# Transformer block stack: feed-forwards, latent attention, state-space scan and grouped attention

A Trainium2 kernel in raw Bass, and a series of changes to it. Each change is traced through the code, then its result is given.

The kernel keeps the hidden state `h` resident in SBUF as 8 blocks of 128 rows by 768 columns and runs four gated feed-forwards, two attention layers and a state-space layer over it. The sync queue streams weight blocks into a ring of four slots; for the feed-forwards ScalarE and VectorE split each block into `w_hi` and `w_lo`, and `three_products` forms each product from three matmuls per PSUM column range. The 4096 PSUM columns are mostly used as four pairs of banks, `pair(p)`, or as single banks, `bank(b)`. VectorE adds each gated output block to `h` in `dve_residual` and builds the modulation vectors in `dve_mod` from small matmuls that `pe_mod` issues. Counting semaphores such as `w_used`, `o_res`, `m_mm` and `mod_done` order the engines, and also order dependent instructions on one engine.

## The inputs

The reference program's inputs, by name, type and shape:

~~~text
x: float32 [1, 512, 1024]
c: float32 [1, 1024]
ctx: float32 [1, 256, 1024]
c_ctx: float32 [1024]
w_mod: float32 [2, 1024, 9216]
b_mod: float32 [2, 9216]
w_ff1_in: float32 [2, 1024, 5632]
w_ff1_out: float32 [2, 2816, 1024]
w_ff2_in: float32 [2, 1024, 5632]
w_ff2_out: float32 [2, 2816, 1024]
w_in_e: float32 [1, 1024, 3296]
conv_w: float32 [1, 5, 1536]
conv_b: float32 [1, 1536]
dt_bias: float32 [1, 2, 16]
a_log: float32 [1, 2, 16]
d_skip: float32 [1, 16]
ssd_norm: float32 [1, 1024]
mla_qa_norm: float32 [1, 384]
w_qb: float32 [1, 384, 1536]
mla_kv_norm: float32 [1, 256]
w_kvb: float32 [1, 256, 2048]
mla_qn_norm: float32 [1, 128]
mla_qr_norm: float32 [1, 64]
mla_kn_norm: float32 [1, 128]
mla_kr_norm: float32 [1, 64]
w_out_e: float32 [1, 2048, 1024]
w_in_o: float32 [1, 1024, 1536]
gqa_q_norm: float32 [1, 64]
gqa_k_norm: float32 [1, 64]
sink: float32 [1, 16]
w_out_o: float32 [1, 1024, 1024]
~~~

## The kernel

This version passes the check below. Parts that the changes do not touch are left out, as marked.

~~~python
from contextlib import ExitStack
import numpy as np
import concourse.bass as bass
from concourse import mybir
F32 = mybir.dt.float32
F32R = mybir.dt.float32r
ACT = mybir.ActivationFunctionType
ALU = mybir.AluOpType
AX = mybir.AxisListType.X
P = 128
D = 1024
DB = D // P
SEQ, CTX = 512, 256
T = SEQ + CTX
GRID_W = 64
FFN = 2816
FB = FFN // P
EPS = 1e-6
NT = T // P
SEGS = ((0, SEQ, 0), (SEQ, T, 1))
Z0, XBC0, DT0, QA0, CKV0, KR0 = 0, 1024, 2560, 2592, 2976, 3232
HEADS, SP = 16, 64
MH, DN, DR, DV = 8, 128, 64, 128
QH, KVH, HD = 16, 4, 64
PART = (8, 8, 6)
RING = 4
SLOT = 8 * P
C_ID, C_ONE, C_BLK, C_UF, C_UB, C_TF, C_TB, C_MP, C_MN, C_SW, C_COS, C_SIN = (
    0, 128, 256, 384, 512, 640, 768, 896, 1024, 1152, 1280, 1792)
C_ALL = 2304
NEG = -1.0e30
VA_MOD, VA_C, VA_CC, VA_N = 0, 72, 80, 88
VB_MOD, VB_SSD, VB_QA, VB_KV, VB_QN, VB_KN, VB_QR, VB_KR, VB_GQ, VB_GK, VB_CB, VB_N = (
    0, 72, 80, 83, 85, 86, 87, 88, 89, 90, 91, 103)
VC_N = 60
# ... lines 36 to 64 left out
def head_norm_items():
# ... lines 66 to 77 left out
    for i in range(8):
        items.append(dict(kind="gq", i=i, start=True, stop=True, rope=True, t=SEQ))
    norms = ropes = 0
    for it in items:
# ... lines 82 to 86 left out
def build(nc, a, out):
    items, n_even = head_norm_items()
    norms_to = lambda m: sum(x["stop"] for x in items[:m])
    ropes_to = lambda m: sum(x["rope"] for x in items[:m])
    with ExitStack() as ctx:
        def sb(name, cols):
            return ctx.enter_context(nc.sbuf_tensor(name, [P, cols], F32))
        def sem(name):
            return ctx.enter_context(nc.semaphore(name))
        ps = ctx.enter_context(nc.psum_tensor("ps", [P, 4096], F32))
        def pair(p, n=T):
            return ps[:, 1024 * p:1024 * p + n]
        def bank(b, c0=0, c1=512):
            return ps[:, 512 * b + c0:512 * b + c1]
        h_sb = sb("h_sb", DB * T)
        arena = -(-nc.sbuf_base // 32) * 32
        def at(name, first, cols, dt=F32):
            return nc.alloc_sbuf_tensor_at(name, [P, cols], dt, offset=arena + 4 * first)
        u_sb = at("u_sb", 0, 8 * T)
        big = at("big", 8 * T, 22 * T)
        mix = at("mix", 30 * T, 21 * T)
        u_hi, u_lo = at("u_hi", 0, 8 * T, F32R), at("u_lo", 8 * T, 8 * T, F32R)
        hid_hi, hid_lo = at("hid_hi", 16 * T, PART[0] * T, F32R), at("hid_lo", 24 * T, PART[0] * T, F32R)
        hid_f = at("hid_f", 32 * T, 2 * T)
        m_first = at("m_first", 20 * T, 8 * D)
        m_in = at("m_in", 34 * T, 2 * D)
        m_sum = at("m_sum", 37 * T, 6 * D)
        w_hi, w_lo = (at(n, 51 * T - 4 * SLOT + 2 * SLOT * i, 2 * SLOT, F32R) for i, n in enumerate(("w_hi", "w_lo")))
        sb("stretch", (arena - nc.sbuf_base) // 4 + 51 * T)
        ring = sb("ring", RING * SLOT)
# ... lines 117 to 125 left out
        u = u_sb[:, :].rearrange("p (b t) -> p b t", t=T)
        u_hi, u_lo, hid_hi, hid_lo, hid_f = (
            x[:, :].rearrange("p (b t) -> p b t", t=T) for x in (u_hi, u_lo, hid_hi, hid_lo, hid_f))
        def c_(at, n=P):
            return cst[:, at:at + n]
# ... lines 131 to 157 left out
        PADC = T + 6
# ... lines 159 to 211 left out
        def slot(s, k, m=P):
            return ring[:, s * SLOT:s * SLOT + k * m].rearrange("p (k m) -> p k m", m=m)
        class Filler:
            def __init__(self, sp):
                self.sp, self.n = sp, 0
# ... lines 217 to 230 left out
            def __init__(self, eng):
                self.eng, self.n, self.landed = eng, 0, [0] * RING
            def get(self, i=None, per=0, c=0, parts=1):
                s = (self.n + c) % RING
                if i is None:
                    self.landed[s] += parts
                    self.n += 1
                    self.eng.wait_ge(w_full[s], 16 * self.landed[s])
                else:
                    self.eng.wait_ge(w_full[s], i * (16 * per // RING) + 16 * (self.landed[s] + c // RING + 1))
                return s
            def passed(self, count):
                for _ in range(count):
                    self.landed[self.n % RING] += 1
                    self.n += 1
            def passed_items(self, m0, m1):
                for it in items[m0:m1]:
                    self.landed[self.n % RING] += 2 if it["kind"] in ("qr", "gq") else 1
                    self.n += 1
            def passed_v(self, parts):
                for _ in range(2):
                    self.landed[self.n % RING] += parts
                    self.n += 1
        def block(w, k0, k, c0, m=P):
            return lambda s: [(slot(s, k, m), w[:, k0:k0 + k, bass.ds(c0, m)])]
        OUT = [(w_oute, 8, 8, T, 1, qn), (w_oute, 0, 8, T, 1, xs), (w_outo, 0, 8, SEQ, 4, go)]
        FF_NORM = [0, 2, 3, 5]
        FF_T = [T, T, T, SEQ]
        PARTS = range(len(PART))
# ... lines 260 to 262 left out
        R_MLA, R_SSD, R_GQA = 0, 1, 2
        R_FF = lambda i_f, part: 3 + len(PART) * i_f + part
        RUN = ([R_FF(0, x) for x in PARTS] + [R_MLA, R_SSD] + [R_FF(1, x) for x in PARTS]
               + [R_FF(2, x) for x in PARTS] + [R_GQA] + [R_FF(3, x) for x in PARTS])
        RES = {r: DB * i for i, r in enumerate(RUN)}
        MODS = {(0, 0): [(0, 2), (1, 1), (1, 0)], (0, 1): [(1, 2), (2, 1), (2, 0)], (0, 2): [(2, 2)],
                (1, 0): [(3, 1), (3, 0), (3, 2)], (1, 1): [(4, 1), (4, 0), (4, 2)],
                (2, 0): [(5, 1), (5, 0), (5, 2)]}
        JOBS = [(0, 1), (0, 0)] + [x for key in sorted(MODS) for x in MODS[key]]
        JOB = {x: i for i, x in enumerate(JOBS)}
# ... lines 273 to 280 left out
        def sync_out(f, r):
            w, k0, nk = OUT[r][:3]
            with f.sp.Fori(1, DB // RING + 1) as i:
                for dd in range(-RING, 0):
                    f.put(block(w, k0, nk, i * (RING * P) + dd * P), i, RING, dd)
            f.n += DB
        BASE, SPLIT = {}, {}
        n_ = m_ = 0
        def ff_names(i_f):
            return [x for part in PARTS for x in (("ffi", i_f, part), ("out", R_FF(i_f, part)))]
# ... lines 291 to 302 left out
        CHUNK = {}
        for name in BASE:
            if name[0] == "ffi":
                CHUNK |= {SPLIT[name] + c: BASE[name] + c for c in range(2 * PART[name[2]])}
            elif name[0] == "out" and name[1] >= 3:
                CHUNK |= {SPLIT[name] + c: BASE[name] + c for c in range(DB)}
        FH = {(i_f, part): FB * i_f + sum(PART[:part]) for i_f in range(4) for part in PARTS}
        def act_split(act, s, m, cols, i=None, per=0):
            act.copy(w_hi[:, (m % 2) * SLOT:(m % 2) * SLOT + cols], ring[:, s * SLOT:s * SLOT + cols]).then_inc(w_split_hi, 1)
        def dve_split(dve, s, m, cols, i=None, per=0):
            s = CHUNK[m] % RING
            if i is None:
                dve.wait_ge(w_split_hi, m + 1)
            else:
                dve.wait_ge(w_split_hi, i * per + (m + 1))
            b = (m % 2) * SLOT
            dve.tensor_tensor(w_lo[:, b:b + cols], ring[:, s * SLOT:s * SLOT + cols], w_hi[:, b:b + cols],
                              ALU.subtract).then_inc(w_split_lo, 1)
        def three_products(pe, p, m, k, hi, lo, t, start, stop):
            wh, wl = (w[:, (m % 2) * SLOT + P * k:(m % 2) * SLOT + P * k + P] for w in (w_hi, w_lo))
            cs = [(c0, min(t, c0 + 512)) for c0 in range(0, t, 512)]
            for n, (w, x) in enumerate(((wh, hi), (wh, lo), (wl, hi))):
                for c0, c1 in cs:
                    mm = pe.matmul(pair(p)[:, c0:c1], w, x[:, c0:c1], start=start and n == 0, stop=stop and n == 2)
            return mm
        def mod_group(g):
            return mod[:, 48 * g:48 * g + 48].rearrange("p (q d s) -> p q d s", q=3, d=8)
        def bmod(g):
            v = va if g < 3 else vb
            return v[:, g % 3 * 24:g % 3 * 24 + 24].rearrange("p (q d) -> p q d", q=3)
        NORM_T = [T, T, T, T, T, SEQ]
        NORM_AFTER = [None, R_FF(0, 2), R_SSD, R_FF(1, 2), R_FF(2, 2), R_GQA]
        def h_ready(eng, n, d):
            if n == 0:
                eng.wait_ge(h_loaded, d + 1)
            else:
                eng.wait_ge(o_res, RES[NORM_AFTER[n]] + d + 1)
        def act_rstd(act, n, ar=None):
            t = NORM_T[n]
            for d in range(DB):
                if ar is not None and d >= DB - 2:
                    act_early(act, ar, FF_NORM.index(n), d - DB + 2)
                h_ready(act, n, d)
                if n or d >= 2:
                    if 8 * n + d - 1 > 0:
                        act.wait_ge(n_ss, 8 * n + d - 1)
                act.activation(sqn[:, d % 2, :t], h[:, d, :t], ACT.Square).then_inc(n_sq, 1)
            act.wait_ge(n_ss, 8 * n + 8)
            if n == 0:
                act.wait_ge(eps_set, 1)
            act.activation(rsn[:, :t], pair(3, t), ACT.Ln, bias=eps, scale=1.0 / D).then_inc(n_ln, 1)
            act.wait_ge(n_ln, n + 1)
            act.activation(rsn[:, :t], rsn[:, :t], ACT.Exp, scale=-0.5).then_inc(n_rs, 1)
        def act_norm(act, n, ar=None):
            act_rstd(act, n, ar)
            act_shift(act, n)
        def act_shift(act, n):
            t = NORM_T[n]
            for d in range(DB):
                act.wait_ge(n_t, 8 * n + d + 1)
                src, dst = (hid_f[:, d % 2], u_hi[:, d]) if n in FF_NORM else (u[:, d], u[:, d])
                for t0, t1, s in SEGS:
                    if t0 < t:
                        x = act.activation(dst[:, t0:t1], src[:, t0:t1], ACT.Identity,
                                           bias=mod_group(n)[:, 0, d, s:s + 1])
                x.then_inc(n_u, 1)
# ... lines 369 to 378 left out
        def dve_norm(dve, n):
            t = NORM_T[n]
            if n in FF_NORM:
                for c in range(2):
                    dve_early(dve, FF_NORM.index(n), c)
            dve.wait_ge(n_rs, n + 1)
            dve.wait_ge(mod_done, max(JOB[n, 0], JOB[n, 1]) + 1)
            for q in range(DB + 1):
                if q < DB:
                    h_ready(dve, n, q)
                    dst = hid_f[:, q % 2] if n in FF_NORM else u[:, q]
                    if n in FF_NORM and q >= 2:
                        dve.wait_ge(n_lo, 8 * FF_NORM.index(n) + q - 1)
                    for t0, t1, s in SEGS:
                        if t0 < t:
                            x = dve.scalar_tensor_tensor(out=dst[:, t0:t1], in0=h[:, q, t0:t1],
                                                         scalar=mod_group(n)[:, 1, q, s:s + 1],
                                                         in1=rsn[:, t0:t1], op0=ALU.mult, op1=ALU.mult)
                    x.then_inc(n_t, 1)
                d = q - 1
                if d >= 0 and n in FF_NORM:
                    dve.wait_ge(n_u, 8 * n + d + 1)
                    for t0, t1, s in SEGS:
                        if t0 < t:
                            x = dve.scalar_tensor_tensor(out=u_lo[:, d, t0:t1], in0=hid_f[:, d % 2, t0:t1],
                                                         scalar=mod_group(n)[:, 0, d, s:s + 1],
                                                         in1=u_hi[:, d, t0:t1], op0=ALU.add, op1=ALU.subtract)
                    x.then_inc(n_lo, 1)
        def mod_src(x, k):
            g, q = x
            return w_mod[g // 3][:, k, (g % 3 * 3 + q) * D:(g % 3 * 3 + q + 1) * D]
        def pool_mod_first(pool):
            for n in range(n_first):
                if n >= 8:
                    pool.wait_ge(m_used, n - 7)
                pool.dma_start(m_first[:, D * (n % 8):D * (n % 8) + D],
                               mod_src(JOBS[n // DB], n % DB)).then_inc(m_came[n % 8], 16)
        def pool_mod(pool, i_f, part):
            if part == 0:
                pool.wait_ge(n_t, 8 * (FF_NORM[i_f] + 1))
            for n, x, k, _ in PIECES[i_f, part]:
                if n >= n_first + 2:
                    pool.wait_ge(m_used, n - 1)
                pool.dma_start(m_in[:, D * (n % 2):D * (n % 2) + D], mod_src(x, k)).then_inc(m_full[n % 2], 16)
        def m_add(dve, w, k, slot_):
            for s in range(2):
                at_, by = m_sum[:, D * (2 * slot_ + s):D * (2 * slot_ + s) + D], sc[:, 2 * k + s:2 * k + s + 1]
                if k:
                    x = dve.scalar_tensor_tensor(out=at_, in0=w, scalar=by, in1=at_, op0=ALU.mult, op1=ALU.add)
                else:
                    x = dve.tensor_scalar(at_, w, by, None, ALU.mult)
            x.then_inc(m_used, 1)
        def dve_mod_first(dve, job):
            for k in range(DB):
                n = DB * job + k
                if n == 0:
                    dve.wait_ge(sc_done, 1)
                if k:
                    dve.wait_ge(m_used, n)
                dve.wait_ge(m_came[n % 8], 16 * (n // 8 + 1))
                m_add(dve, m_first[:, D * (n % 8):D * (n % 8) + D], k, job)
        def dve_mod_piece(dve, n, x, k, slot_, first, jobs):
            if k:
                dve.wait_ge(m_used, n - jobs + 1)
            elif first:
                dve.wait_ge(m_mm, first)
            dve.wait_ge(m_full[n % 2], 16 * ((n - n_first) // 2 + 1))
            m_add(dve, m_in[:, D * (n % 2):D * (n % 2) + D], k, slot_)
        def pe_mod(pe, x, slot_, used):
            pe.wait_ge(m_used, used)
            q = x[1]
            for d in range(DB):
                for s in range(2):
                    c0 = 16 * q + 2 * d + s
                    mm = pe.matmul(bank(4 + slot_, c0, c0 + 1), m_sum[:, D * (2 * slot_ + s) + P * d:D * (2 * slot_ + s) + P * d + P],
                                   ones[:, 0:1], start=True, stop=True)
            mm.then_inc(m_mm, 1)
        def dve_mod(dve, x, slot_):
            g, q = x
            dve.wait_ge(m_mm, JOB[x] + 1)
            raw = bank(4 + slot_, 16 * q, 16 * q + 16).rearrange("p (d s) -> p d s", s=2)
            m = mod_group(g)
            for s in range(2):
                y = dve.scalar_tensor_tensor(out=m[:, q, :, s], in0=raw[:, :, s],
                                             scalar=1.0 if q == 1 else 0.0, in1=bmod(g)[:, q, :],
                                             op0=ALU.add, op1=ALU.add)
            y.then_inc(mod_raw, 1)
            dve.wait_ge(mod_raw, JOB[x] + 1)
            dve.tensor_scalar(m[:, q, :, :], m[:, q, :, :], 0.5 if q == 2 and g % 3 != 1 else 1.0, None,
                              ALU.mult).then_inc(mod_done, 1)
        def sync_ffi(f, i_f, part):
            def body(i):
                for jj in range(2):
                    for up in range(2):
                        col = up * FFN + (sum(PART[:part]) + jj) * P
                        f.put(block(w_ffi[i_f], 0, 8, i * (2 * P) + col), i, 4, 2 * jj + up)
            body(0)
            with f.sp.Fori(1, PART[part] // 2) as i:
                body(i)
            f.n += 2 * PART[part]
        def pe_ffi(pe, dr, i_f, part):
# ... lines 480 to 482 left out
            def body(i):
                for jj in range(2):
                    for up, sem_ in ((0, f_silu), (1, f_prod)):
                        v = b + jj - 1
                        if not isinstance(i, int):
                            pe.wait_ge(sem_, i * 2 + v)
                        elif v > 0:
                            pe.wait_ge(sem_, v)
                        mm_ = m + 2 * jj + up
                        pe.wait_ge(w_split_lo, i * 4 + (mm_ + 1))
                        for k in range(DB):
                            if isinstance(i, int) and jj == 0 and up == 0 and part == 0:
                                pe.wait_ge(n_lo, 8 * i_f + k + 1)
                            mm = three_products(pe, 2 * up + jj, mm_, k, u_hi[:, k], u_lo[:, k], t, k == 0, k == DB - 1)
                        mm.then_inc(w_used, 1)
# ... lines 498 to 501 left out
        def act_ffi(act, ar, i_f, part):
            t, n, m, b = FF_T[i_f], BASE["ffi", i_f, part], SPLIT["ffi", i_f, part], FH[i_f, part]
            def body(i):
                for jj in range(2):
                    for up in range(2):
                        c = 2 * jj + up
                        if not part and isinstance(i, int) and not i and not jj:
                            continue
                        s = ar.get(i, 4, c)
                        v = i * 4 + (n + c - 1)
                        if not isinstance(v, int) or v > 0:
                            act.wait_ge(w_used, v)
                        act_split(act, s, m + c, SLOT)
                    if not isinstance(i, int) or jj:
                        round_hidden(act, i * 2 + (jj - 1), 1 - jj, i * 2 + (b + jj), t)
                    act.wait_ge(w_used, i * 4 + (n + 2 * jj + 1))
                    v = b + jj - 1
                    if not isinstance(i, int):
                        act.wait_ge(f_lo, i * 2 + v)
                    elif v > 0:
                        act.wait_ge(f_lo, v)
                    act.activation(hid_f[:, jj, :t], pair(jj, t), ACT.Silu).then_inc(f_silu, 1)
            body(0)
            with act.Fori(1, PART[part] // 2) as i:
                body(i)
            ar.passed(2 * PART[part])
        def round_hidden(act, j, q, done, t):
            act.wait_ge(f_prod, done)
            dst = hid_hi[:, j:j + 1, :t] if isinstance(j, int) else hid_hi[:, bass.ds(j, 1), :t]
            act.copy(dst, hid_f[:, q:q + 1, :t]).then_inc(f_hi, 1)
        def mods_used(i_f, part):
            return PIECES[i_f, part][-1][0] + 1
        def dve_ffi(dve, dv, i_f, part):
            pieces = PIECES.get((i_f, part))
            t, n, m, b = FF_T[i_f], BASE["ffi", i_f, part], SPLIT["ffi", i_f, part], FH[i_f, part]
            rounds = PART[part]
            def mods(i, jj, spot):
                if pieces is None:
                    return
                u = (2 * i + jj) * 3 + spot
                per = -(-len(pieces) // (3 * rounds))
                jobs = len(MODS[i_f, part])
                for piece in pieces[per * u:per * u + per]:
                    dve_mod_piece(dve, *piece, JOB[MODS[i_f, part][0]], jobs)
            def body(i):
                for jj in range(2):
                    if part or not isinstance(i, int) or i or jj:
                        dve_split(dve, 0, m + 2 * jj, SLOT, i, 4)
                    j = i * 2 + (jj - 1)
                    if not isinstance(j, int) or j >= 0:
                        dve.wait_ge(w_used, i * 4 + (n + 2 * jj))
                        dve.wait_ge(f_silu, i * 2 + (b + jj))
                        q = 1 - jj
                        dve.tensor_tensor(hid_f[:, q, :t], hid_f[:, q, :t], pair(2 + q, t), ALU.mult).then_inc(f_prod, 1)
                    mods(i, jj, 0)
                    if part or not isinstance(i, int) or i or jj:
                        dve_split(dve, 0, m + 2 * jj + 1, SLOT, i, 4)
                    mods(i, jj, 1)
                    if not isinstance(j, int) or j >= 0:
                        dve.wait_ge(f_hi, i * 2 + (b + jj))
                        d = (lambda x: x[:, j:j + 1, :t] if isinstance(j, int) else x[:, bass.ds(j, 1), :t])
                        dve.tensor_tensor(d(hid_lo), hid_f[:, q:q + 1, :t], d(hid_hi), ALU.subtract).then_inc(f_lo, 1)
                    mods(i, jj, 2)
            if pieces is not None:
                for i in range(PART[part] // 2):
                    body(i)
            else:
                body(0)
                with dve.Fori(1, PART[part] // 2) as i:
                    body(i)
            dv.n += 2 * PART[part]
        def act_early(act, ar, i_f, c):
            n = BASE["ffi", i_f, 0]
            s = ar.get(0, 4, c)
            if n + c > 1:
                act.wait_ge(w_used, n + c - 1)
            act_split(act, s, SPLIT["ffi", i_f, 0] + c, SLOT)
        def dve_early(dve, i_f, c):
            dve_split(dve, 0, SPLIT["ffi", i_f, 0] + c, SLOT)
# ... lines 581 to 588 left out
        def dve_out_ff(dve, dv, r):
            w, k0, nk, t, g, (i_f, part) = OUT[r]
            b, q = BASE["out", r], (nk - 1) % 2
            for x in range(DB + 2):
                if x < DB:
                    dve_split(dve, dv.n % RING, SPLIT["out", r] + x, P * nk)
                    dv.n += 1
                if x == 0:
                    dve.wait_ge(w_used, b)
                    dve.wait_ge(f_silu, FH[i_f, part] + nk)
                    dve.tensor_tensor(hid_f[:, q, :t], hid_f[:, q, :t], pair(2 + q, t), ALU.mult).then_inc(f_prod, 1)
                if x == 1:
                    dve.wait_ge(f_hi, FH[i_f, part] + nk)
                    dve.tensor_tensor(hid_lo[:, nk - 1, :t], hid_f[:, q, :t], hid_hi[:, nk - 1, :t],
                                      ALU.subtract).then_inc(f_lo, 1)
                jobs = MODS.get((i_f, part), [])
                if jobs and x == 2:
                    dve_mod(dve, jobs[0], 0)
                    dve.wait_ge(mod_done, JOB[jobs[0]] + 1)
                if x >= 2:
                    dve_residual(dve, r, x - 2)
                if x == 6:
                    for slot_, job in enumerate(jobs):
                        if slot_:
                            dve_mod(dve, job, slot_)
        def pe_out(pe, dr, r):
            w, k0, nk, t, g, src = OUT[r]
            ff = r >= 3
            if ff:
                pe.wait_ge(f_lo, FH[src] + nk - 1)
            mods = MODS.get(src, []) if ff else []
            def body(i, first_round):
                for dd in range(RING):
                    v = i * RING + (RES[r] + dd - 1)
                    if not isinstance(v, int) or v > 0:
                        pe.wait_ge(o_res, v)
                    if ff:
                        m = SPLIT["out", r] + dd
                        pe.wait_ge(w_split_lo, i * RING + (m + 1))
                    else:
                        s = dr.get(i, RING, dd)
                    for k in range(nk):
                        first, last = k == 0, k == nk - 1
                        if ff:
                            if first_round and dd == 0 and last:
                                pe.wait_ge(f_lo, FH[src] + nk)
                            mm = three_products(pe, dd % 2, m, k, hid_hi[:, k], hid_lo[:, k], t, first, last)
                            continue
                        for c0 in range(0, t, 512):
                            c1 = min(t, c0 + 512)
                            mm = pe.matmul(pair(dd % 2)[:, c0:c1], slot(s, nk)[:, k, :],
                                           src[:, k, c0:c1], start=first, stop=last)
                    mm.then_inc(w_used, 1)
                    if i * RING + dd < len(mods):
                        pe_mod(pe, mods[i * RING + dd], i * RING + dd, mods_used(*src))
            for i in range(DB // RING):
                body(i, i == 0)
            dr.passed(DB)
        def dve_residual(dve, r, d):
            t, g = OUT[r][3:5]
            dve.wait_ge(w_used, BASE["out", r] + d + 1)
            for t0, t1, s in SEGS:
                if t0 < t:
                    x = dve.scalar_tensor_tensor(out=h[:, d, t0:t1], in0=pair(d % 2)[:, t0:t1],
                                                 scalar=mod_group(g)[:, 2, d, s:s + 1],
                                                 in1=h[:, d, t0:t1], op0=ALU.mult, op1=ALU.add)
            x.then_inc(o_res, 1)
        def dve_out(dve, r):
            for d in range(DB):
                dve_residual(dve, r, d)
        GAIN = {"qn": VB_QN, "kn": VB_KN, "qr": VB_QR, "kr": VB_KR, "gq": VB_GQ, "gk": VB_GK}
        WIDTH = {"qa": 384, "ckv": 256, "kr": 64, "qn": 128, "kn": 128, "qr": 64, "gk": 64, "gq": 64}
        DST = {"qa": qa, "ckv": ckv, "qn": qn, "kn": kn, "qr": qr, "gk": gk, "gq": gq}
        def dst_of(it):
            return kr if it["kind"] == "kr" else DST[it["kind"]][:, it["i"], :]
        def gain_of(it):
            k = {"qa": VB_QA + it["i"], "ckv": VB_KV + it["i"]}.get(it["kind"], GAIN.get(it["kind"]))
            return vb[:, k:k + 1]
# ... lines 667 to 687 left out
        def item_in(it):
            return {"qn": (3, qa), "qr": (3, qa), "kn": (2, ckv)}.get(it["kind"], (8, u))
# ... lines 690 to 700 left out
        def pe_items(pe, dr, m0, m1, norm_n):
            for q in range(m0, m1 + 2):
                if q < m1:
# ... lines 704 to 712 left out
                    for k in range(nk):
                        for c0 in range(0, it["t"], 512):
                            c1 = min(it["t"], c0 + 512)
                            if it["kind"] == "kr":
                                for e in range(2):
                                    mm = pe.matmul(pair(q % 2)[64 * e:64 * e + 64, c0:c1], slot(s, 8)[:, k, 0:64],
                                                   src[:, k, c0:c1], start=k == 0, stop=k == nk - 1)
                            else:
                                mm = pe.matmul(pair(q % 2)[:, c0:c1], slot(s, nk)[:, k, :], src[:, k, c0:c1],
                                               start=k == 0, stop=k == nk - 1)
                    mm.then_inc(w_used, 1)
                m = q - 1
                if m0 <= m < m1:
                    it = items[m]
                    pe.wait_ge(hn_sq, m + 1)
                    if it["start"] and it["norm"] > 0:
                        pe.wait_ge(hn_ln, it["norm"])
                    w = blk64 if WIDTH[it["kind"]] == 64 else ones
                    for c0 in range(0, it["t"], 512):
                        c1 = min(it["t"], c0 + 512)
                        mm = pe.matmul(pair(2)[:, c0:c1], w, sqh[:, m % 2, c0:c1], start=it["start"], stop=it["stop"])
                    mm.then_inc(hn_ss, 1)
                m = q - 2
                if m0 <= m < m1 and items[m]["rope"]:
                    it = items[m]
                    pe.wait_ge(hn_n, it["norm"] + 1)
                    if it["nrope"] > 0:
                        pe.wait_ge(hn_sin, it["nrope"])
                    pe.matmul(bank(6), c_(C_SW), dst_of(it)[:, 0:SEQ], start=True, stop=True).then_inc(hn_rp, 1)
        def act_items(act, m0, m1, base):
            for q in range(m0, m1 + 1):
                if q < m1:
                    it = items[q]
                    t = it["t"]
                    act.wait_ge(w_used, base + q - m0 + 1)
                    if q >= 2:
                        act.wait_ge(hn_ss, q - 1)
                    act.activation(sqh[:, q % 2, :t], pair(q % 2, t), ACT.Square).then_inc(hn_sq, 1)
                    act.activation(dst_of(it)[:, :t], pair(q % 2, t), ACT.Identity,
                                   scale=gain_of(it)).then_inc(hn_raw, 1)
                m = q - 1
                if m0 <= m and items[m]["stop"]:
                    it = items[m]
                    t, nn = it["t"], it["norm"]
                    act.wait_ge(hn_ss, m + 1)
                    if nn >= 2:
                        act.wait_ge(hn_n, nn - 1)
                        last = [x for x in items if x["stop"]][nn - 2]
                        if last["rope"]:
                            act.wait_ge(hn_fin, last["nrope"] + 1)
                    act.activation(rsh[:, nn % 2, :t], pair(2, t), ACT.Ln, bias=eps,
                                   scale=1.0 / WIDTH[it["kind"]]).then_inc(hn_ln, 1)
                    act.wait_ge(hn_ln, nn + 1)
                    act.activation(rsh[:, nn % 2, :t], rsh[:, nn % 2, :t], ACT.Exp, scale=-0.5).then_inc(hn_rs, 1)
        def dve_items(dve, m0, m1):
            for m in range(m0, m1):
# ... lines 769 to 778 left out
                if it["rope"]:
                    d, nr = dst_of(it)[:, 0:SEQ], it["nrope"]
                    tmp = rsh[:, nn % 2, 0:SEQ]
                    dve.wait_ge(hn_rp, nr + 1)
                    dve.tensor_tensor(tmp, cst[:, C_SIN:C_SIN + SEQ], bank(6), ALU.mult).then_inc(hn_sin, 1)
                    dve.tensor_tensor(d, d, cst[:, C_COS:C_COS + SEQ], ALU.mult).then_inc(hn_cos, 1)
                    dve.wait_ge(hn_sin, nr + 1)
                    dve.wait_ge(hn_cos, nr + 1)
# ... lines 787 to 810 left out
        def dve_v(dve, which):
            m, dst, base = (512, vt, BASE["v_e"]) if which == "e" else (P, gv, BASE["v_o"])
            off = 0 if which == "e" else 10
            for half in range(2):
                for n in range(NT):
                    if n < NT - 1:
                        dve.wait_ge(v_mm, off + 5 * half + n + 1)
                    else:
                        dve.wait_ge(w_used, base + half + 1)
                    dve.tensor_copy(dst[:, n, m * half:m * half + m], bank((half * NT + n) % 4, 0, m)).then_inc(v_done, 1)
        units = []
        for hh in range(MH):
# ... lines 823 to 911 left out
        def dve_attend(dve, u0, u1):
            for q in range(u0, u1 + 3):
# ... lines 914 to 946 left out
                if u0 <= i < u1:
                    x = units[i]
                    dve.wait_ge(at_pv, i + 1)
                    dve.tensor_copy(x["out"], bank(6 + i % 2)[x["o"]:x["o"] + x["m"], 0:P]).then_inc(at_o, 1)
        PJ = [("dt", 0)] + [("c", i) for i in range(12)] + [("z", i) for i in range(8)]
        def sync_proj(f):
# ... lines 953 to 962 left out
            def product(q, m, s):
                for k in range(DB):
                    for c0 in range(0, T, 512):
                        c1 = min(T, c0 + 512)
                        mm = pe.matmul(pair(q % 4)[0:m, c0:c1], slot(s, 8, m)[:, k, :], u[:, k, c0:c1],
                                       start=k == 0, stop=k == DB - 1)
                mm.then_inc(w_used, 1)
# ... lines 970 to 980 left out
        def act_proj(act):
            b = BASE["proj"]
            for q in range(len(PJ) + 1):
                if q < len(PJ):
# ... lines 985 to 988 left out
                    elif kind == "c":
                        if i == 0:
                            act.wait_ge(pad_zero, 1)
                        if i >= 2:
                            act.wait_ge(cv_tap, 5 * (i - 1))
                        act.copy(pad[:, i % 2, 2:2 + SEQ], pair(q % 4)[:, 0:SEQ]).then_inc(cv_pad, 1)
                        act.copy(pad[:, i % 2, 4 + SEQ:4 + T], pair(q % 4)[:, SEQ:T]).then_inc(pj_ev, 1)
                    else:
                        act.activation(z[:, i, :], pair(q % 4), ACT.Silu).then_inc(pj_ev, 1)
                if q >= 2 and PJ[q - 1][0] == "c":
                    i = PJ[q - 1][1]
                    act.wait_ge(cv_tap, 5 * (i + 1))
                    dst = xs[:, i, :] if i < 8 else bc[:, i - 8, :]
                    bias = vb[:, VB_CB + i:VB_CB + i + 1]
                    act.activation(dst[:, 0:SEQ], cv[:, i % 2, 0:SEQ], ACT.Silu, bias=bias)
                    act.activation(dst[:, SEQ:T], cv[:, i % 2, 2 + SEQ:2 + T], ACT.Silu, bias=bias).then_inc(cv_out, 1)
            act.wait_ge(pj_ev, 1)
            act.activation(dtw[:, 1, :], dtw[:, 0, :], ACT.Abs).then_inc(dt_abs, 1)
            act.wait_ge(dt_abs, 1)
            act.activation(dtw[:, 1, :], dtw[:, 1, :], ACT.Exp, scale=-1.0).then_inc(dt_exp, 1)
            act.wait_ge(dt_exp, 1)
            act.activation(dtw[:, 2, :], dtw[:, 1, :], ACT.Ln, bias=1.0).then_inc(dt_ln, 1)
            act.activation(aexp, alog, ACT.Exp).then_inc(a_exp, 1)
        def dve_proj(dve):
            dve.wait_ge(at_o, n_mla)
            dve.wait_ge(o_res, RES[R_MLA] + 8)
            for b in range(2):
                dve.memset(pad[:, b, 0:2], 0.0)
                dve.memset(pad[:, b, 2 + SEQ:4 + SEQ], 0.0)
                x = dve.memset(pad[:, b, 4 + T:6 + T], 0.0)
            x.then_inc(pad_zero, 1)
# ... lines 1020 to 1041 left out
        ORDER = ((4, 5, 0, 1, 2, 3), (5, 4, 3, 2, 1, 0))
# ... lines 1043 to 1064 left out
        def dve_turn(dve):
            dve.wait_ge(tk_dt, 1)
            dve.tensor_copy(mix[:, 14848:15232], bank(0, 0, 384)).then_inc(tk_dtc, 1)
            for c in range(NT):
                dve.wait_ge(tk_x, c + 1)
                dve.tensor_copy(xtok[:, c, :], pair(1 + c % 2, 1024)).then_inc(tk_xc, 1)
            for c2 in range(3):
                dve.wait_ge(tk_b, c2 + 1)
                dve.tensor_copy(big[:, 20 * T + 512 * c2:20 * T + 512 * c2 + 512], bank(6 + c2 % 2)).then_inc(tk_bc, 1)
            dve.wait_ge(dc_exp, 1)
            dve.tensor_tensor(wdt[:, 0], dec[:, 0:96].rearrange("p (c h) -> p c h", c=NT), dtk[:, 0, :, 0:16], ALU.mult)
            dve.tensor_tensor(wdt[:, 1], dec[:, 96:192].rearrange("p (c h) -> p c h", c=NT), dtk[:, 0, :, 16:32],
                              ALU.mult).then_inc(dc_w, 1)
        def pe_decay(pe):
            pe.wait_ge(tk_dtc, 1)
            pe.matmul(bank(0, 0, 96), c_(C_UF), dtk[:, 1, :, 0:16], start=True, stop=True)
            pe.matmul(bank(0, 96, 192), c_(C_UB), dtk[:, 1, :, 16:32], start=True, stop=True)
            pe.matmul(bank(0, 192, 384), ones, dtk[:, 1, :, :], start=True, stop=True).then_inc(dc_mm, 1)
        def act_decay(act):
            act.wait_ge(dc_mm, 1)
            act.activation(dec[:, 0:384], bank(0, 0, 384), ACT.Exp).then_inc(dc_exp, 1)
        STEPS = [(g, dr_, k) for g in range(2) for k in range(5) for dr_ in range(2)]
        def head_bc(v, n):
            return v.rearrange("p (h o) -> p h o", o=1).broadcast_to([P, v.shape[-1], n])
# ... lines 1089 to 1115 left out
        def dve_states(dve, g):
            ndec = 8 * g
            for q in range(10 * g, 10 * g + 10):
# ... lines 1119 to 1121 left out
                if k == 0:
                    dve.wait_ge(s_mm, q + 1)
                    dve.tensor_copy(s, bank(6 + q % 2)).then_inc(s_st, 1)
                    continue
                dve.wait_ge(s_st, q - 1)
# ... lines 1127 to 1132 left out
                dve.wait_ge(s_mm, q + 1)
                dve.tensor_tensor(s, s, bank(6 + q % 2), ALU.add).then_inc(s_st, 1)
        def pe_gram(pe, g):
            for c in range(NT):
# ... lines 1137 to 1146 left out
        def dve_gram(dve, g):
            for c in range(NT):
                dve.wait_ge(g_mm, NT * g + c + 1)
                for dr_, tri in ((0, C_TF), (1, C_TB)):
                    dve.tensor_tensor(gg[:, c, dr_, :], c_(tri), bank(6 + c % 2, 0, P), ALU.mult).then_inc(g_done, 1)
        YU = [(g, c, hf) for g in range(2) for c in range(NT) for hf in range(2)]
        def pool_y(pool, g):
# ... lines 1154 to 1173 left out
        def pe_y(pe, g):
            for v in range(12 * g, 12 * g + 13):
                if v < 12 * g + 12:
# ... lines 1177 to 1185 left out
                    pe.matmul(bank(b + 1), ones, rr[:, v % 2, 0, :], start=True, stop=True)
                    pe.matmul(bank(b + 2), ones, rr[:, v % 2, 1, :], start=True, stop=True).then_inc(y_seg, 1)
                w = v - 1
                if w >= 12 * g:
# ... lines 1190 to 1211 left out
        def act_y(act, g):
            for v in range(12 * g, 12 * g + 12):
                act.wait_ge(y_seg, v + 1)
                if v >= 2:
                    act.wait_ge(y_mm, v - 1)
                act.activation(ee[:, v % 2, :], ps[:, 1536 * (v % 2):1536 * (v % 2) + 1536], ACT.Exp).then_inc(y_exp, 1)
        def dve_y(dve, g):
            for v in range(12 * g, 12 * g + 13):
# ... lines 1220 to 1245 left out
        def pool_merge(pool):
            pool.wait_ge(y_out, 24)
            for b in range(8):
                pool.tensor_tensor(xs[:, b, :], xs[:, b, :], z[:, b, :], ALU.mult).then_inc(m_z, 1)
# ... lines 1250 to 1271 left out
        def dve_merge(dve):
            for b in range(8):
                dve.wait_ge(m_rs, b // 4 + 1)
                dve.wait_ge(m_sq, b + 1)
                dve.scalar_tensor_tensor(out=xs[:, b, :], in0=xs[:, b, :], scalar=vb[:, VB_SSD + b:VB_SSD + b + 1],
                                         in1=rsn, op0=ALU.mult, op1=ALU.mult).then_inc(m_y, 1)
        def sync_ff(f, i_f):
            for part in PARTS:
                sync_ffi(f, i_f, part)
                sync_out(f, R_FF(i_f, part))
        def pe_ff(pe, dr, i_f):
            for part in PARTS:
                pe_ffi(pe, dr, i_f, part)
                pe_out(pe, dr, R_FF(i_f, part))
        def act_ff(act, ar, i_f):
            for part in PARTS:
                act_ffi(act, ar, i_f, part)
                act_out_ff(act, ar, R_FF(i_f, part))
        def dve_ff(dve, dv, i_f):
            for part in PARTS:
                dve_ffi(dve, dv, i_f, part)
                dve_out_ff(dve, dv, R_FF(i_f, part))
        block_ = ctx.enter_context(nc.Block())
        @block_.sync
        def _(sp):
# ... lines 1297 to 1346 left out
            for n in range(SEQ // P):
                sp.wait_ge(out_c, 2 * n + 2)
                sp.dma_start(out[P * n:P * n + P, :], xin[:, n, :]).then_inc(out_st, 16)
            sp.wait_ge(out_st, 16 * (SEQ // P))
        @block_.tensor
        def _(pe):
# ... lines 1353 to 1410 left out
        def _(act):
            act.wait_ge(c_in, 32)
            act.activation(sc[:, :].rearrange("p (k s) -> p s k", s=2),
                           ct[:, :].rearrange("p (s k) -> p s k", s=2), ACT.Silu).then_inc(sc_done, 1)
            ar = Drainer(act)
            act.wait_ge(vec_t, 1)
            for n, (v, rn) in enumerate(((va, VA_N), (vb, VB_N), (vc, VC_N))):
                act.copy(v[:, :], bank(7)[:, P * n:P * n + rn]).then_inc(vec_done, 1)
            for d in range(DB):
                act.wait_ge(xt_done, d + 1)
# ... lines 1421 to 1444 left out
            act_ff(act, ar, 3)
            for n in range(SEQ // P):
                act.wait_ge(out_t, n + 1)
                act.wait_ge(w_used, n_)
                act.copy(xin[:, n, 0:512], pair(2 + n % 2, 1024)[:, 0:512]).then_inc(out_c, 1)
                act.copy(xin[:, n, 512:1024], pair(2 + n % 2, 1024)[:, 512:1024]).then_inc(out_c, 1)
        @block_.vector
        def _(dve):
            dve.memset(eps, EPS).then_inc(eps_set, 1)
            for job in range(2):
                dve_mod_first(dve, job)
            dve.wait_ge(vec_done, 3)
            for job in range(2):
                dve_mod(dve, JOBS[job], job)
            dv = Drainer(dve)
            dv.n = BASE["ffi", 0, 0]
            dve_norm(dve, 0)
            dve_ff(dve, dv, 0)
            dve_norm(dve, 1)
            dve_items(dve, 0, n_even)
            dve_v(dve, "e")
            dve_attend(dve, 0, n_mla)
            dv.n = BASE["out", R_MLA]
# ... lines 1468 to 1499 left out
INPUTS = ["x", "c", "ctx", "c_ctx", "w_mod", "b_mod", "w_ff1_in", "w_ff1_out", "w_ff2_in", "w_ff2_out",
# ... lines 1501 to 1503 left out
def kernel(**inputs):
# ... lines 1505 to 1511 left out
    for name, v in arrays.items():
        sent[f"in_{name}"] = v
        aps[name] = nc.dram_tensor(f"in_{name}", v.shape, mybir.dt.from_np(v.dtype), kind="ExternalInput").ap()
    out = nc.dram_tensor("out_h", (SEQ, D), F32, kind="ExternalOutput").ap()
# ... lines 1516 to 1519 left out
~~~

## The check

Each version is built for the chip and then run in the instruction-level simulator with its race detector on. The run must end, and the outputs must be finite and agree with the reference within bounds. A version can fail by a data race (a PSUM bank conflict among them), a semaphore race, a deadlock, NaN or inf, wrong values, a read of memory that it has not written, or a refusal by the build. The simulator fills memory that was never written with NaN and refuses most reads of bytes that still belong to an earlier tile.

## Change 1, to the kernel above

~~~diff
--- before.py
+++ after.py
@@ -96,6 +96,16 @@
         ps = ctx.enter_context(nc.psum_tensor("ps", [P, 4096], F32))
         def pair(p, n=T):
             return ps[:, 1024 * p:1024 * p + n]
+        HALF = T // 2
+        def cuts(t):
+            return [(c0, c0 + HALF) for c0 in (0, HALF)] if t == T else [(0, t)]
+        def ps_at(p, c0, c1):
+            b = c0 // HALF
+            return ps[:, 1024 * p + 512 * b + c0 - HALF * b:1024 * p + 512 * b + c1 - HALF * b]
+        def halves(p):
+            return ps[:, 1024 * p:1024 * p + 1024].rearrange("p (b c) -> p b c", b=2)[:, :, 0:HALF]
+        def two(x):
+            return x.rearrange("p (b c) -> p b c", b=2)
         def bank(b, c0=0, c1=512):
             return ps[:, 512 * b + c0:512 * b + c1]
         h_sb = sb("h_sb", DB * T)
@@ -647,9 +657,11 @@
         def dve_residual(dve, r, d):
             t, g = OUT[r][3:5]
             dve.wait_ge(w_used, BASE["out", r] + d + 1)
-            for t0, t1, s in SEGS:
+            whole = r < 3 or t < T
+            for t0, t1, s in SEGS if whole else ((0, HALF, 0), (HALF, SEQ, 0), (SEQ, T, 1)):
                 if t0 < t:
-                    x = dve.scalar_tensor_tensor(out=h[:, d, t0:t1], in0=pair(d % 2)[:, t0:t1],
+                    x = dve.scalar_tensor_tensor(out=h[:, d, t0:t1],
+                                                 in0=pair(d % 2)[:, t0:t1] if whole else ps_at(d % 2, t0, t1),
                                                  scalar=mod_group(g)[:, 2, d, s:s + 1],
                                                  in1=h[:, d, t0:t1], op0=ALU.mult, op1=ALU.add)
             x.then_inc(o_res, 1)
~~~

The change adds PSUM layout helpers and makes `dve_residual` read full-length feed-forward products through `ps_at`, in three column ranges instead of two. Two things are to be checked: whether the columns `ps_at` addresses are those `three_products` writes for that output block, and whether the three ranges cover `h` once with the right `mod_group(g)` column, `o_res` being raised after the last.

`ps_at(p, c0, c1)` puts a column c of 384 or more at `1024 * p + 512 + c - 384`, so the three ranges read offsets 0–383, 512–639 and 640–895 of pair `d % 2`. The writer, `three_products`, is untouched: with t = 768 its `cs` is (0, 512) and (512, 768), stored through `pair(p)[:, c0:c1]` at offsets 0–767. So `h` columns 384–511 receive product columns 512–639, and `h` columns 512–767 are fed from 640–895. Offsets 768–895 lie past everything `three_products` stores, in `pe_ffi` as in `pe_out`.

The ranges (0, 384, 0), (384, 512, 0) and (512, 768, 1) cover `h` once, change `s` at SEQ as `SEGS` does, and `o_res` is raised by the last instruction. That place holds.

`R_FF(0, 0)` is 3 and its t is T, so `whole` is already false at the first residual. For d = 0 the first two instructions read written columns of pair 0. The third runs into 128 PSUM columns that its producer left unwritten; any data lying there would still be the wrong columns.

Verdict: it reads memory that it has not written, or goes out of bounds.

Result: the version read memory that it had not written, or went out of bounds.

~~~text
RuntimeError: Attempt to read data for psum tensor ps (id: 1) accessed memory that's partially uninitialized
~~~

## Change 2, to the kernel above

~~~diff
--- before.py
+++ after.py
@@ -604,7 +604,6 @@
                 jobs = MODS.get((i_f, part), [])
                 if jobs and x == 2:
                     dve_mod(dve, jobs[0], 0)
-                    dve.wait_ge(mod_done, JOB[jobs[0]] + 1)
                 if x >= 2:
                     dve_residual(dve, r, x - 2)
                 if x == 6:
~~~

The change removes the wait on `mod_done` that followed `dve_mod(dve, jobs[0], 0)` in `dve_out_ff`. Two things are to be checked: whether every read of `mod_group(g)[:, 2]` in `dve_residual` is ordered by a semaphore after the final `tensor_scalar` write in `dve_mod`, and whether the readers of the other `mod_group` rows, in `dve_norm` and `act_shift`, remain ordered behind `mod_done`.

`MODS[0, 0]` starts with (0, 2), the gate row of group 0, and `JOB` of it is 2. At x == 2, `dve_mod` writes that row with two `scalar_tensor_tensor` instructions, waits for `mod_raw` at 3, and rewrites it in place with a `tensor_scalar` by 0.5 that raises `mod_done`. `dve_residual(dve, r, 0)` comes next on the same queue and takes `mod_group(g)[:, 2, d, s:s + 1]` as its scalar. Its only wait is `w_used`, which the PE raises after matmuls that do not depend on that row.

Program order is then all that separates write and read. The Trainium skill's VectorE page says the pipeline DRAIN does not make such a same-engine read-after-write safe: a `[P, 1]` scalar operand written by the previous instruction is read stale. The first residual races with the halving of its own gate.

`dve_norm` still waits for `mod_done` at `max(JOB[n, 0], JOB[n, 1]) + 1` before rows 0 and 1, and `act_shift` follows through `n_t`. Those rows stay ordered; row 2 is read without synchronization.

Verdict: it fails with a data race.

Result: the version failed with a data race.

~~~text
RaceCondition: Single-core race (core 0)
READ(mod) without proper synchronization with prior op WRITE(mod) which is DVE instruction #157, but this READ is only synchronized with DVE instructions through #156.
Prior Instruction I-17740 : DVE TensorScalarPtr wait:S[mod_raw]>=3 out=[dt.float32@mod_set+32:[[288, 128], [1, 16]]] in=[dt.float32@mod_set+32:[[288, 128], [1, 16]], 0.5] op0=AluOpType.mult reverse0=False op1=AluOpType.bypass reverse1=False apply_transpose=False is_tensor_scalar_addr=False is_scalar_tensor_tensor=False is_tensor_tensor_scan=False negate_second_output=False  update:S[mod_done]++1
[cut]
~~~

## Change 3, to the kernel above

~~~diff
--- before.py
+++ after.py
@@ -13,6 +13,7 @@
 SEQ, CTX = 512, 256
 T = SEQ + CTX
 GRID_W = 64
+LN_EXP = "natural_log_exp_and_others"
 FFN = 2816
 FB = FFN // P
 EPS = 1e-6
@@ -96,6 +97,16 @@
         ps = ctx.enter_context(nc.psum_tensor("ps", [P, 4096], F32))
         def pair(p, n=T):
             return ps[:, 1024 * p:1024 * p + n]
+        HALF = T // 2
+        def cuts(t):
+            return [(c0, c0 + HALF) for c0 in (0, HALF)] if t == T else [(0, t)]
+        def ps_at(p, c0, c1):
+            b = c0 // HALF
+            return ps[:, 1024 * p + 512 * b + c0 - HALF * b:1024 * p + 512 * b + c1 - HALF * b]
+        def halves(p):
+            return ps[:, 1024 * p:1024 * p + 1024].rearrange("p (b c) -> p b c", b=2)[:, :, 0:HALF]
+        def two(x):
+            return x.rearrange("p (b c) -> p b c", b=2)
         def bank(b, c0=0, c1=512):
             return ps[:, 512 * b + c0:512 * b + c1]
         h_sb = sb("h_sb", DB * T)
@@ -320,10 +331,10 @@
                               ALU.subtract).then_inc(w_split_lo, 1)
         def three_products(pe, p, m, k, hi, lo, t, start, stop):
             wh, wl = (w[:, (m % 2) * SLOT + P * k:(m % 2) * SLOT + P * k + P] for w in (w_hi, w_lo))
-            cs = [(c0, min(t, c0 + 512)) for c0 in range(0, t, 512)]
+            cs = cuts(t)
             for n, (w, x) in enumerate(((wh, hi), (wh, lo), (wl, hi))):
                 for c0, c1 in cs:
-                    mm = pe.matmul(pair(p)[:, c0:c1], w, x[:, c0:c1], start=start and n == 0, stop=stop and n == 2)
+                    mm = pe.matmul(ps_at(p, c0, c1) if t == T else pair(p)[:, c0:c1], w, x[:, c0:c1], start=start and n == 0, stop=stop and n == 2)
             return mm
         def mod_group(g):
             return mod[:, 48 * g:48 * g + 48].rearrange("p (q d s) -> p q d s", q=3, d=8)
@@ -339,6 +350,7 @@
                 eng.wait_ge(o_res, RES[NORM_AFTER[n]] + d + 1)
         def act_rstd(act, n, ar=None):
             t = NORM_T[n]
+            act.preload_act_table_set(LN_EXP)
             for d in range(DB):
                 if ar is not None and d >= DB - 2:
                     act_early(act, ar, FF_NORM.index(n), d - DB + 2)
@@ -520,7 +532,10 @@
                         act.wait_ge(f_lo, i * 2 + v)
                     elif v > 0:
                         act.wait_ge(f_lo, v)
-                    act.activation(hid_f[:, jj, :t], pair(jj, t), ACT.Silu).then_inc(f_silu, 1)
+                    if t == T:
+                        act.activation(two(hid_f[:, jj, :]), halves(jj), ACT.Silu).then_inc(f_silu, 1)
+                    else:
+                        act.activation(hid_f[:, jj, :t], pair(jj, t), ACT.Silu).then_inc(f_silu, 1)
             body(0)
             with act.Fori(1, PART[part] // 2) as i:
                 body(i)
@@ -531,6 +546,10 @@
             act.copy(dst, hid_f[:, q:q + 1, :t]).then_inc(f_hi, 1)
         def mods_used(i_f, part):
             return PIECES[i_f, part][-1][0] + 1
+        def dve_prod(dve, q, t):
+            if t == T:
+                return dve.tensor_tensor(two(hid_f[:, q, :]), two(hid_f[:, q, :]), halves(2 + q), ALU.mult)
+            return dve.tensor_tensor(hid_f[:, q, :t], hid_f[:, q, :t], pair(2 + q, t), ALU.mult)
         def dve_ffi(dve, dv, i_f, part):
             pieces = PIECES.get((i_f, part))
             t, n, m, b = FF_T[i_f], BASE["ffi", i_f, part], SPLIT["ffi", i_f, part], FH[i_f, part]
@@ -552,7 +571,7 @@
                         dve.wait_ge(w_used, i * 4 + (n + 2 * jj))
                         dve.wait_ge(f_silu, i * 2 + (b + jj))
                         q = 1 - jj
-                        dve.tensor_tensor(hid_f[:, q, :t], hid_f[:, q, :t], pair(2 + q, t), ALU.mult).then_inc(f_prod, 1)
+                        dve_prod(dve, q, t).then_inc(f_prod, 1)
                     mods(i, jj, 0)
                     if part or not isinstance(i, int) or i or jj:
                         dve_split(dve, 0, m + 2 * jj + 1, SLOT, i, 4)
@@ -596,7 +615,7 @@
                 if x == 0:
                     dve.wait_ge(w_used, b)
                     dve.wait_ge(f_silu, FH[i_f, part] + nk)
-                    dve.tensor_tensor(hid_f[:, q, :t], hid_f[:, q, :t], pair(2 + q, t), ALU.mult).then_inc(f_prod, 1)
+                    dve_prod(dve, q, t).then_inc(f_prod, 1)
                 if x == 1:
                     dve.wait_ge(f_hi, FH[i_f, part] + nk)
                     dve.tensor_tensor(hid_lo[:, nk - 1, :t], hid_f[:, q, :t], hid_hi[:, nk - 1, :t],
@@ -647,9 +666,11 @@
         def dve_residual(dve, r, d):
             t, g = OUT[r][3:5]
             dve.wait_ge(w_used, BASE["out", r] + d + 1)
-            for t0, t1, s in SEGS:
+            whole = r < 3 or t < T
+            for t0, t1, s in SEGS if whole else ((0, HALF, 0), (HALF, SEQ, 0), (SEQ, T, 1)):
                 if t0 < t:
-                    x = dve.scalar_tensor_tensor(out=h[:, d, t0:t1], in0=pair(d % 2)[:, t0:t1],
+                    x = dve.scalar_tensor_tensor(out=h[:, d, t0:t1],
+                                                 in0=pair(d % 2)[:, t0:t1] if whole else ps_at(d % 2, t0, t1),
                                                  scalar=mod_group(g)[:, 2, d, s:s + 1],
                                                  in1=h[:, d, t0:t1], op0=ALU.mult, op1=ALU.add)
             x.then_inc(o_res, 1)
~~~

The change splits full-length feed-forward products into two 384-column halves, one per PSUM bank, and preloads an activation table set in `act_rstd`. Two things are to be checked: whether `three_products`, the `Silu` read, `dve_prod` and `dve_residual` agree on where each column lies, and whether every activation run after the `LN_EXP` preload finds its function in the active set.

With t = 768, `cuts` gives (0, 384) and (384, 768), and `ps_at` stores them at offsets 0–383 and 512–895 of the pair. Each matmul stays inside one 512-column bank, and each bank gets its own `start` matmul. `halves` takes columns 0–383 of both banks and `two` cuts a 768-column `hid_f` row at 384, so `Silu` and `dve_prod` meet every column where it was written; `dve_ffi` and `dve_out_ff` both call `dve_prod`. `dve_residual` maps 384–511 to 512–639 and 512–767 to 640–895. With t = 512, writer and readers all use `pair`; for r < 3, `pe_out` writes `pair` and `whole` selects it. The layouts agree, in the same two banks that the existing waits guard.

`act_rstd` runs `Square`, `Ln` and `Exp`, and `natural_log_exp_and_others` holds both `Exp` and `Ln`. The build places a load before any activation whose function the active set lacks, so `Square` and the later `Silu` find theirs. The preload raises no semaphore and sits on ScalarE's strict FIFO queue, so results and counts are unchanged.

Verdict: it passes the check.

Result: the version passed the check.
